# A change to a kernel

A Trainium2 kernel in raw Bass for eight cores. Each change is traced through the code before it is run; then its result is given, and at the end why.

## The inputs

From the reference program:

~~~python
D_MODEL = 2048
BATCH = 2
SEQ = 4096
DEPTH = 4
DEC_BATCH = 8
DEC_SEQ = 16
PAST_LEN = 4096
CHUNK = 64
CONV_DIM = D_MODEL // 4
CONV_WIDTH = 31
SWA_HEAD_DIM = 64
SWA_DIM = D_MODEL // 2
SWA_HEADS = SWA_DIM // SWA_HEAD_DIM
SWA_KV_HEADS = 2
SWA_GROUP = SWA_HEADS // SWA_KV_HEADS
SWA_KV_DIM = SWA_KV_HEADS * SWA_HEAD_DIM
WINDOW = 128
WIN_CHUNKS = WINDOW // CHUNK
MEM_TOKENS = 256
MEM_HEADS = 4
MEM_DIM = D_MODEL // 4
MEM_HEAD_DIM = MEM_DIM // MEM_HEADS
MIX_DIM = CONV_DIM + SWA_DIM + MEM_DIM
NUM_BUCKETS = 32
MAX_DISTANCE = 128
EPS = 1e-6
NEG_INF = -1e30
SWA_SCALE = SWA_HEAD_DIM ** -0.5
MEM_SCALE = MEM_HEAD_DIM ** -0.5
IN_SPLITS = (CONV_DIM, CONV_DIM, CONV_DIM, SWA_DIM, SWA_KV_DIM, SWA_KV_DIM, SWA_DIM, MEM_DIM, MEM_DIM)
IN_DIM = sum(IN_SPLITS)
def setup_inputs(seed: int = 0) -> dict:
    key = jax.random.key(seed)
    ks = jax.random.split(key, 24)
    f32 = jnp.float32
    n = lambda k, s: jax.random.normal(k, s, f32)
    n_win = min(WINDOW, PAST_LEN)
    return {
        "x_prompt": n(ks[0], (BATCH, SEQ, D_MODEL)),
        "x_sample": n(ks[1], (DEC_BATCH, DEC_SEQ, D_MODEL)),
        "mem_prompt": n(ks[2], (BATCH, MEM_TOKENS, D_MODEL)),
        "cache_swa_k": n(ks[3], (DEPTH, DEC_BATCH, n_win, SWA_KV_HEADS, SWA_HEAD_DIM)),
        "cache_swa_v": n(ks[4], (DEPTH, DEC_BATCH, n_win, SWA_KV_HEADS, SWA_HEAD_DIM)),
        "cache_conv": 0.5 * n(ks[5], (DEPTH, DEC_BATCH, CONV_WIDTH - 1, CONV_DIM)),
        "cache_mem_k": n(ks[6], (DEPTH, DEC_BATCH, MEM_TOKENS, MEM_HEADS, MEM_HEAD_DIM)),
        "cache_mem_v": n(ks[7], (DEPTH, DEC_BATCH, MEM_TOKENS, MEM_HEADS, MEM_HEAD_DIM)),
        "norm_g": 1.0 + 0.02 * n(ks[8], (DEPTH, D_MODEL)),
        "w_in": n(ks[9], (DEPTH, D_MODEL, IN_DIM)) * D_MODEL ** -0.5,
        "conv_w": n(ks[10], (DEPTH, CONV_WIDTH, CONV_DIM)) * CONV_WIDTH ** -0.5,
        "conv_b": 0.02 * n(ks[11], (DEPTH, CONV_DIM)),
        "conv_ln_g": 1.0 + 0.02 * n(ks[12], (DEPTH, CONV_DIM)),
        "conv_ln_b": 0.02 * n(ks[13], (DEPTH, CONV_DIM)),
        "w_pw": n(ks[14], (DEPTH, CONV_DIM, CONV_DIM)) * CONV_DIM ** -0.5,
        "b_pw": 0.02 * n(ks[15], (DEPTH, CONV_DIM)),
        "swa_sinks": n(ks[16], (DEPTH, SWA_HEADS)),
        "mem_norm_g": 1.0 + 0.02 * n(ks[17], (DEPTH, D_MODEL)),
        "w_mem_kv": n(ks[18], (DEPTH, D_MODEL, 2 * MEM_DIM)) * D_MODEL ** -0.5,
        "rel_bias": 0.5 * n(ks[19], (NUM_BUCKETS, SWA_HEADS)),
        "w_out": n(ks[20], (DEPTH, MIX_DIM, D_MODEL)) * MIX_DIM ** -0.5,
        "final_norm_g": 1.0 + 0.02 * n(ks[21], (D_MODEL,)),
    }
~~~

## The kernel

This version passes the check below. Parts that the changes do not touch are left out, as marked.

~~~python
import numpy as np
from contextlib import ExitStack
import concourse.bass as bass
import concourse.mybir as mybir
from concourse.bass_utils import run_bass_kernel_spmd
F32 = mybir.dt.float32
BF16 = mybir.dt.bfloat16
U8 = mybir.dt.uint8
ALU = mybir.AluOpType
AF = mybir.ActivationFunctionType
AX = mybir.AxisListType
L = 4
D = 2048
KC = 16
TW = 1536
TWS = TW + 16
NCH = 38
NPAR = 172
EPS = 1e-6
NEG = -1e30
NSLOT = 6
def prepare(x_prompt, x_sample, mem_prompt, cache_swa_k, cache_swa_v, cache_conv, cache_mem_k,
# ... lines 23 to 60 left out
    def pc(v, n):
        return np.asarray(v, np.float32).reshape(n, 128).T
# ... lines 63 to 75 left out
    def t5_np(rel):
        half, exact = 16, 8
        side = np.where(rel > 0, half, 0)
        n = np.abs(rel)
        nf = np.maximum(n, 1).astype(np.float32)
        large = exact + (np.log(nf / np.float32(exact)) / np.float32(np.log(128 / 8)) * np.float32(half - exact)).astype(np.int32)
        large = np.minimum(large, half - 1)
        return side + np.where(n < exact, n, large)
# ... lines 84 to 127 left out
def kernel(**inputs):
    in_maps = prepare(**inputs)
    nc = build_program()
    res = run_bass_kernel_spmd(nc, in_maps, core_ids=list(range(8)))
    return assemble(res.results)
# ... lines 133 to 159 left out
def main_start(l):
    return 128 * (l + 1)
def thirds(t0, parts):
    n = (TW - t0) // 64
    out = []
    for i in range(parts):
        k = n // parts + (1 if i < n % parts else 0)
        out.append((t0, 64 * k + (16 if i == parts - 1 else 0)))
        t0 += 64 * k
    return out
def main_tiles(l):
    return thirds(main_start(l), 3)
def key_tiles(l):
    return thirds(128 * l, 4 if l == 0 else 3)
def glu_tiles(l):
    t = main_tiles(l)
    if l == 0:
        return [(96, 512), (608, 480), (1088, 464)]
    return [(t[0][0] - 32, t[0][1] + 32)] + t[1:]
def value_groups(l):
    j = list(range(l, 12)) + ["s"]
    return [j[i:i + 4] for i in range(0, len(j), 4)]
def tiles_of(l, m):
    return glu_tiles(l) if m < 8 else main_tiles(l)
def kind_of(m):
    return "val" if m < 4 else "glu" if m < 8 else "gate" if m < 12 or 22 <= m < 30 or m >= 34 else "q" if m < 22 else "cq"
def gate_slot(m):
    return m - 8 if m < 12 else m - 18 if m < 30 else m - 22
def swa_items(l):
    return [(c, half) for c in range(2 * (l + 1), 24) for half in range(2)] + [("s", 0)]
def mem_items(l):
    return list(range(l + 1, 12)) + ["s"]
def unit(m, i):
    return ("in", m, i)
def out_units():
    return [(m, i) for m in range(12) for i in range(3)] + [(m, i) for i in range(3) for m in range(12, 16)]
# ... lines 196 to 210 left out
        st += [("key", 0), ("vtok", 0), ("key", 1), ("key", 2)] + [("vtok", g) for g in range(1, len(value_groups(l)))]
# ... lines 212 to 265 left out
PLAN = [(l,) + s for l in range(L) for s in plan(l)]
def blocks_of(s):
    l, kind = s[0], s[1]
# ... lines 269 to 281 left out
def final_key(s):
    l, kind = s[0], s[1]
    return ("mv", l, 1) if kind == "mv" else (kind, l) + s[2:]
def ring_table():
    order, last = [], {}
    for n, s in enumerate(PLAN):
        for b in blocks_of(s):
            if b not in last:
                order.append(b)
            last[b] = n
    return order, {k: (i % NSLOT, i // NSLOT) for i, k in enumerate(order)}, last
def attention_numbers():
    no = {}
    for s in PLAN:
        if s[1] in ("qk", "mqk"):
            no[(s[1], s[0], s[2])] = len(no)
    return no
ATT = attention_numbers()
# ... lines 300 to 303 left out
    def take(key, bank):
        table[key] = (bank, held[bank])
        held[bank] += 1
    def rotate(key, name, banks):
        take(key, banks[rr[name] % len(banks)])
        rr[name] += 1
    for s in PLAN:
        l, kind = s[0], s[1]
        if kind in ("key", "vtok", "in", "mk", "conv", "out"):
# ... lines 313 to 321 left out
        elif kind in ("qk", "mqk"):
# ... lines 323 to 340 left out
        elif kind in ("rstd", "fin"):
# ... lines 342 to 346 left out
        l, kind = s[0], s[1]
# ... lines 348 to 358 left out
NORM_ORDER = list(range(12)) + ["s"]
def place(parts, limit):
    off, out = 0, {}
    for name, shape, dt in parts:
        nb = int(np.prod(shape[1:])) * (2 if dt == BF16 else 4)
        off = (off + 63) // 64 * 64
        out[name] = (off, nb, shape, dt)
        off += nb
    assert off <= limit, (off, limit)
    return out
RQ, RU, RD, RK, RP = 22784, 12416, 15872, 6208, 10240
PARTS = {
# ... lines 371 to 391 left out
NXO = 6
NTH = 2
def build_program():
    nc = bass.Bass("TRN2", target_bir_lowering=False)
    with ExitStack() as es:
        build_body(nc, es)
    mybir.codegen_inst_isa_subclasses(nc)
    return nc
def build_body(nc, es):
    def din(name, shape):
        return nc.dram_tensor(name, list(shape), F32, kind="ExternalInput").ap()
    def dout(name, shape):
        return nc.dram_tensor(name, list(shape), F32, kind="ExternalOutput").ap()
# ... lines 405 to 415 left out
    xscr = nc.dram_tensor("xscr", [128, KC, TWS], F32).ap()
    def sb(name, shape, dt):
        return es.enter_context(nc.sbuf_tensor(name, list(shape), dt))
# ... lines 419 to 421 left out
    rq = sb("rq", [128, RQ], U8)
    ru = sb("ru", [128, RU], U8)
    rd = sb("rd", [128, RD], U8)
    rk = sb("rk", [128, RK], U8)
    rp = sb("rp", [128, RP], U8)
    th = [sb("th%d" % i, [128, 512], F32) for i in range(NTH)]
    mkT = sb("mkT", [128, 4, 256], BF16)
    mvb = sb("mvb", [128, 2, 512], BF16)
    cmkb = sb("cmkb", [128, 4, 256], BF16)
    cmvb = sb("cmvb", [128, 2, 512], BF16)
    wpw = sb("wpw", [128, 4, 512], BF16)
    ksT = sb("ksT", [128, 144], BF16)
    cvb = sb("cvb", [128, 128], BF16)
    vstok = sb("vstok", [16, 128], BF16)
    identb = sb("identb", [128, 128], BF16)
    mhalf = sb("mhalf", [128, 1], F32)
    onesr = sb("onesr", [1, 128], BF16)
    maskr = sb("maskr_s", [1, 384], BF16)
    onesdiv = sb("onesdiv", [128, 128], BF16)
    onesD = sb("onesD", [128, 128], BF16)
    onesD32 = sb("onesD32", [128, 128], F32)
    par = [sb("par%d" % i, [128, NPAR], F32) for i in range(2)]
    hpar = sb("hpar", [128, 12], F32)
    fpar = sb("fpar", [128, 16], F32)
    snk = sb("snk", [128, L, 10], F32)
    nsink = sb("nsink", [128, L, 10], F32)
    memr = sb("memr", [128, 256], F32)
    nm = [sb("nm%d" % i, [128, 4], F32) for i in range(2)]
    den = [sb("den%d" % i, [128, 4], F32) for i in range(2)]
    rden = [sb("rden%d" % i, [128, 4], F32) for i in range(2)]
    usT = sb("usT", [128, 4, 46], BF16)
# ... lines 453 to 458 left out
    psb = [es.enter_context(nc.psum_tensor("ps%d" % i, [128, 512], F32)) for i in range(8)]
    def carve(region, part, name):
        off, nb, shape, dt = PARTS[part][name]
        ap = region[:, off:off + nb].bitcast(dt)
        return ap.rearrange("p (a b) -> p a b", a=shape[1]) if len(shape) == 3 else ap
    qT = carve(rq, "q", "qT"); cvo = carve(rq, "cvo", "cvo")
    uT = carve(ru, "u", "uT")
    bias = carve(rd, "swa", "bias"); bias_s = carve(rd, "swa", "bias_s")
# ... lines 467 to 470 left out
    rst = carve(rd, "kv", "rst")
# ... lines 472 to 480 left out
    rs = carve(rp, "xn2", "rs")
# ... lines 482 to 492 left out
    def memnT(l):
        return memnT0 if l == 0 else memnT_later
    def mst(target, k):
        return mst_first[k % 2] if target == 0 else mst_later[k % 2]
    def acc(l):
        return acc_f if l + 1 == L else acc_l
    def xfin(m):
        return xf_lo[:, m, :] if m < 12 else xf_hi[:, m - 12, :]
    sem = lambda name: es.enter_context(nc.semaphore(name))
    ps_full = [sem("ps_full%d" % i) for i in range(8)]
    ps_free = [sem("ps_free%d" % i) for i in range(8)]
    w_land = [sem("w_land%d" % i) for i in range(NSLOT)]
    const_land = sem("const_land"); cast_land = sem("cast_land"); ones_set = sem("ones_set")
    par_land = sem("par_land"); cache_land = sem("cache_land"); cc_land = sem("cc_land"); bias_land = sem("bias_land")
    xn_land = [sem("xn_land%d" % i) for i in range(3)]
    norm_sq = sem("norm_sq"); norm_rs = sem("norm_rs"); norm_done = sem("norm_done")
    mst_land = [sem("mst_land%d" % i) for i in range(2)]
    msq_set = sem("msq_set"); msq_mm = sem("msq_mm"); memr_set = sem("memr_set"); mem_set = sem("mem_set")
    mv_part = sem("mv_part"); kv_st = [sem("kv_st%d" % i) for i in range(2)]; kvb_set = sem("kvb_set")
    th_set = sem("th_set"); ln_out = sem("ln_out")
    key_st = sem("key_st"); u_set = sem("u_set"); u_scaled = sem("u_scaled"); us_old = sem("us_old"); us_new = sem("us_new")
    conv_st = sem("conv_st"); cache_st = sem("cache_st")
    nsink_set = sem("nsink_set"); nm_set = sem("nm_set"); p_exp = sem("p_exp"); r_set = sem("r_set"); p_nrm = sem("p_nrm")
    pv_half = sem("pv_half"); dg_set = sem("dg_set"); sink_col = sem("sink_col")
    cbb_set = sem("cbb_set"); sqb_set = sem("sqb_set"); m2_set = sem("m2_set"); var_set = sem("var_set")
    lnr_set = sem("lnr_set"); cen_set = sem("cen_set"); cvn_set = sem("cvn_set"); hpar_set = sem("hpar_set"); pw_done = sem("pw_done")
    xo_land = [sem("xo_land%d" % i) for i in range(NXO)]
    xo_st = [sem("xo_st%d" % i) for i in range(NXO)]
    xo_got = sem("xo_got"); sq_add = sem("sq_add"); rstd_set = sem("rstd_set"); h_scaled = sem("h_scaled")
    y_set = sem("y_set"); y_st = sem("y_st")
    bank = bank_table()
    ring_order, slot, last_step = ring_table()
    th_no, th_end = th_table()
    xo_order = [(l, m, i) for l in range(L) for m, i in out_units()]
    xo_no = {k: i for i, k in enumerate(xo_order)}
    add_no = {k: i for i, k in enumerate(k for k in xo_order if k[1] > 0)}
    mst_order = [s for s in PLAN if s[1] in ("msq", "mem")]
    mst_no = {s: i for i, s in enumerate(mst_order)}
    mem_no = {k: i for i, k in enumerate((l, b) for l in range(L) for b in range(len(mem_items(l))))}
    exp_order = [no for k, no in ATT.items() if k[0] == "qk"]
# ... lines 533 to 536 left out
    def wait_full(e, key):
        b, k = bank[key]
        e.wait_ge(ps_full[b], k + 1)
        return psb[b]
    def wait_freed(e, key):
        b, k = bank[key]
        e.wait_ge(ps_free[b], k + 1)
    def freed(key):
        return ps_free[bank[key][0]]
    def scaled_tiles(l, upto):
        return 3 * (l - 1) + sum(1 for t0, n in key_tiles(l) if t0 < upto)
    def swa_first(l):
        return ATT[("qk", l, 0)]
    def swa_keys(l, a):
        c = swa_items(l)[a][0]
        t = c // 2
        return (t - 1, t, 0) if c % 2 == 0 else (t, t - 1, 64)
    def pv_wait(e, no):
        l, kind, a = ATT_ITEMS[no]
        if kind == "mqk":
            wait_full(e, ("mo", l, a))
        else:
            c, half = swa_items(l)[a]
            if c != "s" and half == 0:
                e.wait_ge(pv_half, half_no[(l, c)] + 1)
            else:
                wait_full(e, ("o", l, c))
    ATT_ITEMS = [(k[1], k[0], k[2]) for k in ATT]
    half_no = {k: i for i, k in enumerate((l, c) for l in range(L) for c in range(2 * (l + 1), 24))}
    exp_no = {no: i for i, no in enumerate(exp_order)}
    def exp_count(no):
        return exp_no[no] + 1
    with nc.Block() as block:
        @block.gpsimd
        def _(e):
            def fetch(n):
                key = ring_order[n]
                kind, l, m = key
                s, k = slot[key]
                if n >= NSLOT:
                    old = ring_order[n - NSLOT]
                    if old[0] == "mv" and old[2] < 3:
                        e.wait_ge(mv_part, 3 * old[1] + old[2] + 1)
                    else:
                        b, u = bank[final_key(PLAN[last_step[old]])]
                        e.wait_ge(ps_full[b], u + 1)
                src = {"in": w_in_d, "wo": w_out_d, "mk": w_mk_d, "mv": w_mv_d}[kind]
                e.dma_start(out=ring[s][:, :], in_=src[l, m]).then_inc(w_land[s], 16)
            def caches(l):
                e.dma_start(out=ksT[:, 0:128], in_=ckT_d[l]).then_inc(cache_land, 16)
                e.dma_start(out=cvb[:], in_=cv_d[l]).then_inc(cache_land, 16)
                e.dma_start(out=cmkb[:], in_=cmkT_d[l]).then_inc(cache_land, 16)
                e.dma_start(out=cmvb[:], in_=cmv_d[l]).then_inc(cache_land, 16)
                e.dma_start(out=wpw[:], in_=w_pw_d[l].rearrange("p (m f) -> p m f", m=4)).then_inc(cache_land, 16)
# ... lines 591 to 596 left out
            for n in range(NSLOT, len(ring_order)):
                after.setdefault(last_step[ring_order[n - NSLOT]], []).append(n)
            for i, s in enumerate(PLAN):
                l, kind = s[0], s[1]
                if kind == "out" and s[2] > 0:
                    m, t = s[2], s[3]
                    t0, n = main_tiles(l)[t]
                    a0 = t0 - main_start(l)
                    r = add_no[(l, m, t)]
                    e.wait_ge(xo_got, xo_no[(l, m, t)] + 1)
                    if m > 1:
                        e.wait_ge(sq_add, add_no[(l, m - 1, t)] + 1)
                    e.tensor_tensor(out=acc(l)[:, a0:a0 + n], in0=acc(l)[:, a0:a0 + n], in1=sqt[r % 2][:, 0:n], op=ALU.add).then_inc(sq_add, 1)
                elif kind == "in" and s == (0, "in", 14, 2):
                    caches(0)
                elif kind == "norm":
                    n = 16 if s[2] == "s" else 128
                    wait_freed(e, ("norm", l, s[2]))
                    e.tensor_tensor(out=rs[:, 0:n], in0=rs[:, 0:n], in1=mhalf[:].to_broadcast([128, n]), op=ALU.pow).then_inc(norm_rs, 1)
                elif kind == "msq" and s[2] == 3:
                    wait_freed(e, ("msq", l))
                    e.tensor_tensor(out=memr[:], in0=memr[:], in1=mhalf[:].to_broadcast([128, 256]), op=ALU.pow).then_inc(memr_set, 1)
                elif kind == "lnb":
                    n = main_tiles(l)[s[2]][1]
                    wait_freed(e, ("sq", l, s[2]))
                    e.tensor_tensor(out=var[:, 0:n], in0=var[:, 0:n], in1=mhalf[:].to_broadcast([128, n]), op=ALU.pow).then_inc(lnr_set, 1)
                elif kind in ("rstd", "fin"):
                    p = l - 1 if kind == "rstd" and s[2] == 2 else l
                    t0, n = main_tiles(p)[s[2]]
                    a0 = t0 - main_start(p)
                    wait_freed(e, (kind, l, s[2]))
                    e.tensor_tensor(out=rst[:, a0:a0 + n], in0=rst[:, a0:a0 + n], in1=mhalf[:].to_broadcast([128, n]), op=ALU.pow).then_inc(rstd_set, 1)
                elif kind == "pw" and s[2] == 2 and l + 1 < L:
                    wait_full(e, ("pw", l, 2, 3))
                    caches(l + 1)
                for n in after.get(i, ()):
                    fetch(n)
        @block.sync
        def _(e):
            e.dma_start(out=par[0][:], in_=params_d[0]).then_inc(par_land, 16)
            def load_norm(j):
                k = NORM_ORDER.index(j)
                if k >= 3:
                    e.wait_ge(norm_done, k - 2)
                if j == "s":
                    e.dma_start(out=xn[k % 3][:, :, 0:16], in_=xT_d[:, :, TW:TWS]).then_inc(xn_land[k % 3], 16)
                else:
                    e.dma_start(out=xn[k % 3], in_=xT_d[:, :, j * 128:(j + 1) * 128]).then_inc(xn_land[k % 3], 16)
            def load_mem(s):
                k = mst_no[s]
                q = s[2]
                if k >= 2:
                    p = mst_order[k - 2]
                    if p[1] == "msq":
                        e.wait_ge(msq_set, p[2] + 1)
                    else:
                        e.wait_ge(mem_set, 4 * p[3] + p[2] + 1)
                target = 0 if s[1] == "msq" else s[3]
                e.dma_start(out=mst(target, k), in_=memT_d[:, 4 * q:4 * q + 4, :]).then_inc(mst_land[k % 2], 16)
            def stored(l):
                for i in range(NXO):
                    n = sum(1 for k in range(len(xo_order)) if k % NXO == i and xo_order[k][0] < l)
                    if n:
                        e.wait_ge(xo_st[i], 16 * n)
            def load_xo(k):
                l, m, i = xo_order[k]
                t0, n = main_tiles(l)[i]
                if k >= NXO and xo_order[k - NXO][0] + 1 < L:
                    e.wait_ge(xo_st[k % NXO], 16 * (k // NXO))
                    e.wait_ge(xo_got, k - NXO + 1)
                elif k >= NXO:
                    wait_freed(e, ("out",) + xo_order[k - NXO])
                src = xT_d if l == 0 else xscr
                e.dma_start(out=xo[k % NXO][:, 0:n], in_=src[:, m, t0:t0 + n]).then_inc(xo_land[k % NXO], 16)
# ... lines 671 to 677 left out
            for s in PLAN:
# ... lines 679 to 693 left out
                elif kind == "mv":
# ... lines 695 to 700 left out
                    if l == 0:
                        e.wait_ge(norm_done, len(NORM_ORDER))
                    else:
                        e.wait_ge(h_scaled, 3 * l)
                    e.wait_ge(kvb_set, 6 * (l + 1))
                    e.wait_ge(kv_st[0], 48 * (l + 1))
                    e.wait_ge(kv_st[1], 48 * (l + 1))
                    e.dma_start(out=bias.rearrange("p a b -> p (a b)"), in_=bias_d).then_inc(bias_land, 16)
                    e.dma_start(out=bias_s.rearrange("p a b -> p (a b)"), in_=bias_s_d).then_inc(bias_land, 16)
                elif kind == "key" and s[2] == len(key_tiles(l)) - 1:
# ... lines 711 to 752 left out
        def _(e):
            def begin(key):
                b, k = bank[key]
                if k:
                    e.wait_ge(ps_free[b], k)
                return psb[b]
            def full(key):
                return ps_full[bank[key][0]]
            def weights(b):
                s, k = slot[b]
                e.wait_ge(w_land[s], 16 * (k + 1))
                return ring[s]
            e.wait_ge(ones_set, 1)
            e.wait_ge(cast_land, 32)
            for s in PLAN:
                l, kind = s[0], s[1]
                if kind == "norm":
# ... lines 770 to 773 left out
                    for c in range(KC):
                        mm = e.matmul(ps[:, 0:n], lhsT=onesD[:], rhs=sqn[:, c, 0:n], start=(c == 0), stop=(c == KC - 1))
                    mm.then_inc(full(("norm", l, j)), 1)
                elif kind == "msq":
                    q = s[2]
# ... lines 779 to 784 left out
                    if q == 3:
                        mm.then_inc(full(("msq", l)), 1)
                    else:
                        mm.then_inc(msq_mm, 1)
# ... lines 789 to 849 left out
                        wait_freed(e, ("key", l, len(key_tiles(l)) - 1))
# ... lines 851 to 974 left out
                elif kind == "lna":
                    i = s[2]
                    n = main_tiles(l)[i][1]
                    e.wait_ge(cbb_set, 3 * l + i + 1)
                    ps = begin(("mean", l, i))
                    for c in range(4):
                        mm = e.matmul(ps[:, 0:n], lhsT=onesdiv[:], rhs=cbb[i % 2][:, c, 0:n], start=(c == 0), stop=(c == 3))
                    mm.then_inc(full(("mean", l, i)), 1)
                    e.wait_ge(sqb_set, 3 * l + i + 1)
                    ps = begin(("sq", l, i))
                    for c in range(4):
                        mm = e.matmul(ps[:, 0:n], lhsT=onesdiv[:], rhs=sqb[:, c, 0:n], start=(c == 0), stop=(c == 3))
                    mm.then_inc(full(("sq", l, i)), 1)
                elif kind == "pw":
                    i = s[2]
# ... lines 990 to 993 left out
                    for m in range(4):
                        ps = begin(("pw", l, i, m))
                        for kc in range(4):
                            mm = e.matmul(ps[:, 0:n], lhsT=wpw[:, m, kc * 128:(kc + 1) * 128], rhs=cbb[i % 2][:, kc, 0:n], start=(kc == 0), stop=(kc == 3))
                        mm.then_inc(full(("pw", l, i, m)), 1)
                elif kind == "out":
                    m, i = s[2], s[3]
# ... lines 1001 to 1011 left out
                elif kind in ("rstd", "fin"):
# ... lines 1013 to 1017 left out
                    ps = begin((kind, l, i))
                    e.matmul(ps[:, 0:n], lhsT=onesD32[:], rhs=acc(p)[:, a0:a0 + n], start=True, stop=True).then_inc(full((kind, l, i)), 1)
        @block.scalar
        def _(e):
            def th_buffer(no):
                if no >= NTH:
                    old = th_end[no - NTH]
                    if old[0] == "ln":
                        e.wait_ge(ln_out, 12 * old[1] + 4 * old[2] + old[3] + 1)
                    else:
                        wait_freed(e, old)
                return th[no % NTH]
            for s in PLAN:
                l, kind = s[0], s[1]
                P_ = par[l % 2]
                if kind == "norm":
                    j = s[2]
                    k = NORM_ORDER.index(j)
                    n = 16 if j == "s" else 128
                    e.wait_ge(xn_land[k % 3], 16 * (k // 3 + 1))
                    if k > 0:
                        wait_full(e, ("norm", l, NORM_ORDER[k - 1]))
                    e.activation(out=sqn[:, :, 0:n], in_=xn[k % 3][:, :, 0:n], func=AF.Square).then_inc(norm_sq, 1)
                elif kind == "msq":
                    q, k = s[2], mst_no[s]
                    e.wait_ge(mst_land[k % 2], 16 * (k // 2 + 1))
                    if q > 0:
                        e.wait_ge(msq_mm, q)
                    e.activation(out=sqm[:], in_=mst(0, k)[:], func=AF.Square).then_inc(msq_set, 1)
                elif kind == "mk":
                    key = ("mk", l, s[2])
                    ps = wait_full(e, key)
                    if s[2] >= 2:
                        e.wait_ge(kv_st[s[2] % 2], 16 * (3 * l + 1))
                        e.wait_ge(kvb_set, 6 * l + s[2] - 1)
                    e.activation(out=kvs[s[2] % 2][:, 0:256], in_=ps[:, 0:256], func=AF.Copy).then_inc(freed(key), 1)
                elif kind == "mv":
                    for mt in range(2):
                        key = ("mv", l, mt)
                        ps = wait_full(e, key)
                        e.wait_ge(kv_st[mt], 16 * (3 * l + 2))
                        e.wait_ge(kvb_set, 6 * l + mt + 3)
                        e.activation(out=kvs[mt][:, :], in_=ps[:, :], func=AF.Copy).then_inc(freed(key), 1)
                elif kind == "key":
                    i = s[2]
# ... lines 1063 to 1065 left out
                    if t0 + n == TWS:
# ... lines 1067 to 1070 left out
                        e.activation(out=k32, in_=ps[:, n - 144:n], func=AF.Copy)
                        e.activation(out=ksT[:, 128:144], in_=ps[:, n - 16:n], func=AF.Copy).then_inc(freed(key), 1)
                    else:
                        e.activation(out=kT[:, t0:t0 + n], in_=ps[:, 0:n], func=AF.Copy).then_inc(freed(key), 1)
                elif kind == "vtok":
                    g = value_groups(l)[s[2]]
# ... lines 1077 to 1088 left out
                    if g[-1] == "s":
                        x = len(whole)
                        e.activation(out=vstok[:], in_=ps[0:16, x * 128:(x + 1) * 128], func=AF.Copy)
                        mm = e.activation(out=vs32[:], in_=ps[0:16, x * 128:(x + 1) * 128], func=AF.Copy)
                    mm.then_inc(freed(key), 1)
                elif kind == "in":
                    m, i = s[2], s[3]
# ... lines 1096 to 1098 left out
                    if what == "q":
# ... lines 1100 to 1104 left out
                        if i == 2:
                            mm = e.activation(out=qT[:, 11264 + g * 16:11280 + g * 16], in_=ps[:, np_:n], func=AF.Copy, scale=0.125)
                        mm.then_inc(freed(key), 1)
                    elif what == "cq":
                        ps = wait_full(e, key)
                        e.activation(out=cqT[:, m - 30, t0 - 128:t0 - 128 + n], in_=ps[:, 0:n], func=AF.Copy, scale=128 ** -0.5).then_inc(freed(key), 1)
                    elif what == "glu":
                        x = th_buffer(th_no[s])
                        ps = wait_full(e, key)
                        e.activation(out=x[:, 0:n], in_=ps[:, 0:n], func=AF.Tanh, scale=0.5).then_inc(freed(key), 1)
                        if m == 4 and i == 0:
                            e.wait_ge(cc_land, 16 * (l + 1))
                            e.activation(out=usT[:, :, 0:30], in_=cc32[:, :, :], func=AF.Copy, scale=2.0).then_inc(us_old, 1)
                    elif what == "gate":
                        x = th_buffer(th_no[s])
                        ps = wait_full(e, key)
                        e.activation(out=x[:, 0:n], in_=ps[:, 0:n], func=AF.Tanh, scale=0.5).then_inc(th_set, 1)
                elif kind == "qk":
                    no = ATT[("qk", l, s[2])]
# ... lines 1124 to 1143 left out
                elif kind in ("tp", "mtp"):
# ... lines 1145 to 1151 left out
                    if kind == "mtp":
                        n = 16 if mem_items(l)[a] == "s" else 128
                        e.activation(out=x[:, 0:8 * n], in_=ps[:, 0:8 * n], func=AF.Copy).then_inc(freed(key), 1)
                    elif swa_items(l)[a][0] == "s":
                        e.activation(out=x[:, 0:256], in_=ps[:, 0:256], func=AF.Copy)
                        e.activation(out=x[0:16, 512:768], in_=ps[0:16, 512:768], func=AF.Copy).then_inc(freed(key), 1)
                    else:
                        o = swa_keys(l, a)[2]
                        e.activation(out=x[:, 0:512], in_=ps[:, 0:512], func=AF.Copy)
                        e.activation(out=x[o:o + 64, 512:1024], in_=ps[o:o + 64, 512:1024], func=AF.Copy).then_inc(freed(key), 1)
                elif kind == "mqk":
                    no = ATT[("mqk", l, s[2])]
# ... lines 1164 to 1168 left out
                    for hp in range(2):
# ... lines 1170 to 1172 left out
                        for h in (2 * hp, 2 * hp + 1):
                            mm = e.activation(out=pb[no % 3][0:n, h, :], in_=ps[0:n, (h % 2) * 256:(h % 2) * 256 + 256], func=AF.Exp,
                                              bias=nm[no % 2][0:n, h:h + 1], accum_out=den[no % 2][0:n, h:h + 1])
                        mm.then_inc(freed(key), 1)
                elif kind == "conv":
                    c, i = s[2], s[3]
                    t0, n = main_tiles(l)[i]
                    key = ("conv", l, c, i)
                    ps = wait_full(e, key)
                    e.activation(out=cvo[:, c, t0 - 128:t0 - 128 + n], in_=ps[:, 0:n], func=AF.Identity, bias=P_[:, 32 + c:33 + c], scale=0.5).then_inc(freed(key), 1)
                elif kind == "lna":
                    i = s[2]
                    t0, n = main_tiles(l)[i]
                    wait_freed(e, ("conv", l, 3, i))
                    if i > 0:
                        wait_full(e, ("sq", l, i - 1))
                    e.activation(out=sqb[:, :, 0:n], in_=cvo[:, :, t0 - 128:t0 - 128 + n], func=AF.Square).then_inc(sqb_set, 1)
                    ps = wait_full(e, ("mean", l, i))
                    e.activation(out=mean[i % 2][:, 0:n], in_=ps[:, 0:n], func=AF.Copy).then_inc(freed(("mean", l, i)), 1)
                elif kind == "lnb":
                    i = s[2]
                    t0, n = main_tiles(l)[i]
                    e.wait_ge(hpar_set, l + 1)
                    e.wait_ge(cvn_set, 3 * l + i + 1)
                    for c in range(4):
                        x = th_buffer(th_no[s + (c,)])
                        z = cvo[:, c, t0 - 128:t0 - 128 + n]
                        e.activation(out=x[:, 0:n], in_=z, func=AF.Tanh, scale=hpar[:, c:c + 1], bias=hpar[:, 4 + c:5 + c])
                        e.activation(out=z, in_=z, func=AF.Identity, scale=P_[:, 36 + c:37 + c], bias=P_[:, 40 + c:41 + c]).then_inc(th_set, 1)
                elif kind == "pw":
                    i = s[2]
                    n = main_tiles(l)[i][1]
                    for m in range(4):
                        key = ("pw", l, i, m)
                        k = 12 * l + 4 * i + m
                        ps = wait_full(e, key)
                        if k >= 2:
                            e.wait_ge(pw_done, k - 1)
                        e.activation(out=sqt[k % 2][:, 0:n], in_=ps[:, 0:n], func=AF.Identity, scale=0.25, bias=hpar[:, 8 + m:9 + m]).then_inc(freed(key), 1)
                elif kind == "out":
                    m, i = s[2], s[3]
# ... lines 1214 to 1220 left out
                        e.wait_ge(par_land, 16 * (l + 2))
                        e.activation(out=hT[:, m, t0:t0 + n], in_=x[:, 0:n], func=AF.Copy, scale=par[(l + 1) % 2][:, m:m + 1])
                    if m > 0:
                        r = add_no[(l, m, i)]
                        if r >= 2:
                            e.wait_ge(sq_add, r - 1)
                    dst = acc(l)[:, a0:a0 + n] if m == 0 else sqt[r % 2][:, 0:n]
                    if l + 1 < L:
                        e.activation(out=dst, in_=x[:, 0:n], func=AF.Square).then_inc(xo_got, 1)
                    else:
                        np_ = n - 16 if i == 2 else n
                        mm = e.activation(out=dst[:, 0:np_], in_=xfin(m)[:, t0 - 512:t0 - 512 + np_], func=AF.Square)
                        if i == 2:
                            mm = e.activation(out=dst[:, np_:n], in_=xsf[:, m, :], func=AF.Square)
                        mm.then_inc(xo_got, 1)
        @block.vector
        def _(e):
            e.memset(mhalf[:], -0.5)
            e.memset(onesr[:], 1.0)
            e.memset(onesdiv[:], 1.0 / 512)
            e.memset(onesD[:], 1.0 / 2048)
            e.memset(onesD32[:], 1.0 / 2048).then_inc(ones_set, 1)
            e.wait_ge(const_land, 32)
            e.tensor_scalar(out=nsink[:], in0=snk[:], scalar1=-1.0, scalar2=None, op0=ALU.mult).then_inc(nsink_set, 1)
            e.wait_ge(nsink_set, 1)
            for s in PLAN:
                l, kind = s[0], s[1]
                P_ = par[l % 2]
                if kind == "norm":
                    j = s[2]
                    k = NORM_ORDER.index(j)
                    t0, n = (TW, 16) if j == "s" else (128 * j, 128)
                    key = ("norm", l, j)
                    ps = wait_full(e, key)
                    if k > 0:
                        e.wait_ge(norm_done, k)
                    e.tensor_scalar(out=rs[:, 0:n], in0=ps[:, 0:n], scalar1=EPS, scalar2=None, op0=ALU.add).then_inc(freed(key), 1)
                    e.wait_ge(par_land, 16)
                    e.wait_ge(xn_land[k % 3], 16 * (k // 3 + 1))
                    e.wait_ge(norm_rs, k + 1)
                    for c in range(KC):
                        mm = e.scalar_tensor_tensor(out=hT[:, c, t0:t0 + n], in0=xn[k % 3][:, c, 0:n], scalar=P_[:, c:c + 1], in1=rs[:, 0:n], op0=ALU.mult, op1=ALU.mult)
                    mm.then_inc(norm_done, 1)
                elif kind == "msq" and s[2] == 3:
                    ps = wait_full(e, ("msq", l))
                    e.tensor_scalar(out=memr[:], in0=ps[:, 0:256], scalar1=EPS, scalar2=None, op0=ALU.add).then_inc(freed(("msq", l)), 1)
                elif kind == "mem":
                    q, target, k = s[2], s[3], mst_no[s]
                    e.wait_ge(par_land, 16 * (target + 1))
                    e.wait_ge(mst_land[k % 2], 16 * (k // 2 + 1))
                    e.wait_ge(memr_set, 1)
                    for c in range(4):
                        mm = e.scalar_tensor_tensor(out=memnT(target)[:, 4 * q + c, :], in0=mst(target, k)[:, c, :], scalar=par[target % 2][:, 16 + 4 * q + c:17 + 4 * q + c],
                                                    in1=memr[:], op0=ALU.mult, op1=ALU.mult)
                    mm.then_inc(mem_set, 1)
                elif kind == "mk":
                    h = s[2]
                    wait_freed(e, ("mk", l, h))
                    e.tensor_copy(out=mkT[:, h, :], in_=kvs[h % 2][:, 0:256]).then_inc(kvb_set, 1)
                elif kind == "mv":
                    for mt in range(2):
                        wait_freed(e, ("mv", l, mt))
                        e.tensor_copy(out=mvb[:, mt, :], in_=kvs[mt][:, :]).then_inc(kvb_set, 1)
                    e.wait_ge(par_land, 16 * (l + 1))
                    e.tensor_scalar(out=hpar[:], in0=P_[:, 36:48], scalar1=0.5, scalar2=None, op0=ALU.mult).then_inc(hpar_set, 1)
                elif kind == "in":
                    m, i = s[2], s[3]
# ... lines 1288 to 1290 left out
                    if what == "val":
# ... lines 1292 to 1295 left out
                        if i == 2:
                            if m == 0:
                                e.wait_ge(key_st, 64 * (l + 1))
                            e.scalar_tensor_tensor(out=u2[:, m, :], in0=x[:, n - 46:n], scalar=1.0, in1=ps[:, n - 46:n], op0=ALU.add, op1=ALU.mult).then_inc(u_set, 1)
                        e.scalar_tensor_tensor(out=uT[:, m, t0:t0 + n], in0=x[:, 0:n], scalar=1.0, in1=ps[:, 0:n], op0=ALU.add, op1=ALU.mult).then_inc(freed(key), 1)
                        if m == 3 and i == 2:
                            e.wait_ge(u_set, 4 * l + 4)
                            e.tensor_scalar(out=u32[:], in0=u2[:], scalar1=0.5, scalar2=None, op0=ALU.mult).then_inc(u_scaled, 1)
                            e.tensor_copy(out=usT[:, :, 30:46], in_=u2[:, :, 30:46]).then_inc(us_new, 1)
                    elif what == "gate":
# ... lines 1306 to 1308 left out
                        e.scalar_tensor_tensor(out=gy[:, gate_slot(m), t0 - 128:t0 - 128 + n], in0=x[:, 0:n], scalar=1.0, in1=ps[:, 0:n],
                                               op0=ALU.add, op1=ALU.mult).then_inc(freed(key), 1)
                elif kind == "qk":
                    no = ATT[("qk", l, s[2])]
# ... lines 1313 to 1323 left out
                    for kv in range(2):
                        key = ("qk", l, s[2], kv)
                        ps = wait_full(e, key)
                        if c == "s":
                            e.tensor_tensor_reduce(out=x[:, kv, 0:144], in0=ps[:, 0:144], in1=bias_s[:, kv, :], scale=-1.0, scalar=nsink[:, l, 8 + kv:9 + kv],
                                                   op0=ALU.add, op1=ALU.min, accum_out=nm[no % 2][:, kv:kv + 1]).then_inc(freed(key), 1)
                        else:
                            for p in range(2):
                                y = half * 4 + kv * 2 + p
                                mm = e.tensor_tensor_reduce(out=x[:, kv * 2 + p, 0:192], in0=ps[:, p * 256:p * 256 + 192], in1=bias[:, y, :], scale=-1.0,
                                                            scalar=nsink[:, l, y:y + 1], op0=ALU.add, op1=ALU.min,
                                                            accum_out=nm[no % 2][:, kv * 2 + p:kv * 2 + p + 1])
                            mm.then_inc(freed(key), 1)
                elif kind == "nrm":
                    no = ATT[("qk", l, s[2])]
# ... lines 1339 to 1347 left out
                elif kind == "pv":
                    c, half = swa_items(l)[s[2]]
                    if c == "s" or half == 1:
# ... lines 1351 to 1355 left out
                        gd = gy[:, 4:12, t:t + n]
                        e.tensor_tensor(out=gd, in0=ps[:, 0:8 * n].rearrange("p (g i) -> p g i", g=8), in1=gd, op=ALU.mult).then_inc(freed(key), 1)
                elif kind == "mqk":
                    no = ATT[("mqk", l, s[2])]
# ... lines 1360 to 1375 left out
                elif kind == "mpv":
# ... lines 1377 to 1382 left out
                    gd = gy[:, 12:16, t:t + n]
                    e.tensor_tensor(out=gd, in0=ps[:, 0:4 * n].rearrange("p (h i) -> p h i", h=4), in1=gd, op=ALU.mult).then_inc(freed(key), 1)
                elif kind == "dg":
                    c = s[2]
# ... lines 1387 to 1392 left out
                    e.tensor_tensor(out=dgs[c % 2], in0=identb[:].unsqueeze(1).to_broadcast([128, 31, 128]),
                                    in1=P_[:, 48 + c * 31:48 + (c + 1) * 31].unsqueeze(2).to_broadcast([128, 31, 128]), op=ALU.mult).then_inc(dg_set, 1)
                elif kind == "lna":
                    i = s[2]
# ... lines 1397 to 1401 left out
                    if i == 2:
                        wait_full(e, ("pw", l, 0, 3))
                    wait_freed(e, ("conv", l, 3, i))
                    e.tensor_copy(out=cbb[i % 2][:, :, 0:n], in_=cvo[:, :, t0 - 128:t0 - 128 + n]).then_inc(cbb_set, 1)
                elif kind == "lnb":
                    i = s[2]
# ... lines 1408 to 1411 left out
                    wait_freed(e, ("mean", l, i))
                    e.tensor_tensor(out=var[:, 0:n], in0=mn, in1=mn, op=ALU.mult).then_inc(m2_set, 1)
                    ps = wait_full(e, ("sq", l, i))
                    e.wait_ge(m2_set, q + 1)
                    e.scalar_tensor_tensor(out=var[:, 0:n], in0=ps[:, 0:n], scalar=EPS, in1=var[:, 0:n], op0=ALU.add, op1=ALU.subtract).then_inc(freed(("sq", l, i)), 1)
                    e.wait_ge(cbb_set, q + 1)
                    e.wait_ge(sqb_set, q + 1)
                    e.tensor_tensor(out=z, in0=z, in1=mn.unsqueeze(1).to_broadcast([128, 4, n]), op=ALU.subtract).then_inc(cen_set, 1)
                    e.wait_ge(lnr_set, q + 1)
                    e.wait_ge(cen_set, q + 1)
                    e.tensor_tensor(out=z, in0=z, in1=var[:, 0:n].unsqueeze(1).to_broadcast([128, 4, n]), op=ALU.mult).then_inc(cvn_set, 1)
                    for c in range(4):
                        x = th[th_no[s + (c,)] % NTH]
                        e.wait_ge(th_set, th_count[s + (c,)])
                        e.scalar_tensor_tensor(out=cbb[i % 2][:, c, 0:n], in0=x[:, 0:n], scalar=1.0, in1=z[:, c, :], op0=ALU.add, op1=ALU.mult).then_inc(ln_out, 1)
                elif kind == "pw":
                    i = s[2]
                    t0, n = main_tiles(l)[i]
                    wait_freed(e, ("in", l, 11, i))
                    for m in range(4):
                        k = 12 * l + 4 * i + m
                        wait_freed(e, ("pw", l, i, m))
                        gd = gy[:, m, t0 - 128:t0 - 128 + n]
                        e.tensor_tensor(out=gd, in0=sqt[k % 2][:, 0:n], in1=gd, op=ALU.mult).then_inc(pw_done, 1)
                elif kind == "out":
# ... lines 1437 to 1440 left out
                    x = xo[k % NXO]
                    ps = wait_full(e, key)
                    e.wait_ge(xo_land[k % NXO], 16 * (k // NXO + 1))
                    if l + 1 < L:
                        e.tensor_tensor(out=x[:, 0:n], in0=ps[:, 0:n], in1=x[:, 0:n], op=ALU.add).then_inc(freed(key), 1)
                    else:
                        np_ = n - 16 if i == 2 else n
                        if i == 2:
                            e.tensor_tensor(out=xsf[:, m, :], in0=ps[:, np_:n], in1=x[:, np_:n], op=ALU.add)
                        e.tensor_tensor(out=xfin(m)[:, t0 - 512:t0 - 512 + np_], in0=ps[:, 0:np_], in1=x[:, 0:np_], op=ALU.add).then_inc(freed(key), 1)
                elif kind == "rstd":
                    i = s[2]
                    p = l - 1 if i == 2 else l
                    t0, n = main_tiles(p)[i]
                    a0 = t0 - main_start(p)
                    key = ("rstd", l, i)
                    ps = wait_full(e, key)
                    e.tensor_scalar(out=rst[:, a0:a0 + n], in0=ps[:, 0:n], scalar1=EPS, scalar2=None, op0=ALU.add).then_inc(freed(key), 1)
                    e.wait_ge(rstd_set, 3 * p + i + 1)
                    e.wait_ge(xo_got, xo_no[(p, KC - 1, i)] + 1)
                    e.tensor_tensor(out=hT[:, :, t0:t0 + n], in0=hT[:, :, t0:t0 + n],
                                    in1=rst[:, a0:a0 + n].unsqueeze(1).to_broadcast([128, KC, n]), op=ALU.mult).then_inc(h_scaled, 1)
                elif kind == "fin":
                    i = s[2]
                    t0, n = main_tiles(l)[i]
                    a0 = t0 - main_start(l)
                    key = ("fin", l, i)
                    ps = wait_full(e, key)
                    e.tensor_scalar(out=rst[:, a0:a0 + n], in0=ps[:, 0:n], scalar1=EPS, scalar2=None, op0=ALU.add).then_inc(freed(key), 1)
                elif kind == "y":
                    m = s[2]
                    if m == 0:
                        e.wait_ge(rstd_set, 3 * L)
                        wait_freed(e, ("out", l, 15, 2))
                        e.wait_ge(xo_got, len(xo_order))
                        for c in range(KC):
                            mm = e.scalar_tensor_tensor(out=xsf[:, c, :], in0=xsf[:, c, :], scalar=fpar[:, c:c + 1], in1=rst[:, 1024:1040], op0=ALU.mult, op1=ALU.mult)
                        mm.then_inc(y_set, 1)
                    e.scalar_tensor_tensor(out=xfin(m), in0=xfin(m), scalar=fpar[:, m:m + 1], in1=rst[:, 0:1024], op0=ALU.mult, op1=ALU.mult).then_inc(y_set, 1)
~~~

## The check

Each version is built for the chip and then run in the instruction-level simulator with its race detector on. The run must end, and the outputs must be finite and agree with the reference within bounds. A version can fail by a data race, a semaphore race, a deadlock, NaN or inf, wrong values, a read of memory that it has not written, or a refusal by the build. The simulator fills memory that was never written with NaN and refuses most reads of bytes that still belong to an earlier tile.

## Change 1, to the kernel above

~~~diff
--- before.py
+++ after.py
@@ -434,7 +434,6 @@
     cvb = sb("cvb", [128, 128], BF16)
     vstok = sb("vstok", [16, 128], BF16)
     identb = sb("identb", [128, 128], BF16)
-    mhalf = sb("mhalf", [128, 1], F32)
     onesr = sb("onesr", [1, 128], BF16)
     maskr = sb("maskr_s", [1, 384], BF16)
     onesdiv = sb("onesdiv", [128, 128], BF16)
@@ -514,7 +513,7 @@
     conv_st = sem("conv_st"); cache_st = sem("cache_st")
     nsink_set = sem("nsink_set"); nm_set = sem("nm_set"); p_exp = sem("p_exp"); r_set = sem("r_set"); p_nrm = sem("p_nrm")
     pv_half = sem("pv_half"); dg_set = sem("dg_set"); sink_col = sem("sink_col")
-    cbb_set = sem("cbb_set"); sqb_set = sem("sqb_set"); m2_set = sem("m2_set"); var_set = sem("var_set")
+    cbb_set = sem("cbb_set"); sqb_set = sem("sqb_set"); m2_set = sem("m2_set"); lnv_set = sem("lnv_set")
     lnr_set = sem("lnr_set"); cen_set = sem("cen_set"); cvn_set = sem("cvn_set"); hpar_set = sem("hpar_set"); pw_done = sem("pw_done")
     xo_land = [sem("xo_land%d" % i) for i in range(NXO)]
     xo_st = [sem("xo_st%d" % i) for i in range(NXO)]
@@ -609,26 +608,6 @@
                     e.tensor_tensor(out=acc(l)[:, a0:a0 + n], in0=acc(l)[:, a0:a0 + n], in1=sqt[r % 2][:, 0:n], op=ALU.add).then_inc(sq_add, 1)
                 elif kind == "in" and s == (0, "in", 14, 2):
                     caches(0)
-                elif kind == "norm":
-                    n = 16 if s[2] == "s" else 128
-                    wait_freed(e, ("norm", l, s[2]))
-                    e.tensor_tensor(out=rs[:, 0:n], in0=rs[:, 0:n], in1=mhalf[:].to_broadcast([128, n]), op=ALU.pow).then_inc(norm_rs, 1)
-                elif kind == "msq" and s[2] == 3:
-                    wait_freed(e, ("msq", l))
-                    e.tensor_tensor(out=memr[:], in0=memr[:], in1=mhalf[:].to_broadcast([128, 256]), op=ALU.pow).then_inc(memr_set, 1)
-                elif kind == "lnb":
-                    n = main_tiles(l)[s[2]][1]
-                    wait_freed(e, ("sq", l, s[2]))
-                    e.tensor_tensor(out=var[:, 0:n], in0=var[:, 0:n], in1=mhalf[:].to_broadcast([128, n]), op=ALU.pow).then_inc(lnr_set, 1)
-                elif kind in ("rstd", "fin"):
-                    p = l - 1 if kind == "rstd" and s[2] == 2 else l
-                    t0, n = main_tiles(p)[s[2]]
-                    a0 = t0 - main_start(p)
-                    wait_freed(e, (kind, l, s[2]))
-                    e.tensor_tensor(out=rst[:, a0:a0 + n], in0=rst[:, a0:a0 + n], in1=mhalf[:].to_broadcast([128, n]), op=ALU.pow).then_inc(rstd_set, 1)
-                elif kind == "pw" and s[2] == 2 and l + 1 < L:
-                    wait_full(e, ("pw", l, 2, 3))
-                    caches(l + 1)
                 for n in after.get(i, ()):
                     fetch(n)
         @block.sync
@@ -1038,12 +1017,25 @@
                     if k > 0:
                         wait_full(e, ("norm", l, NORM_ORDER[k - 1]))
                     e.activation(out=sqn[:, :, 0:n], in_=xn[k % 3][:, :, 0:n], func=AF.Square).then_inc(norm_sq, 1)
+                    key = ("norm", l, j)
+                    ps = wait_full(e, key)
+                    if k > 0:
+                        e.wait_ge(norm_done, k)
+                    e.activation(out=rs[:, 0:n], in_=ps[:, 0:n], func=AF.Ln, bias=EPS).then_inc(freed(key), 1)
+                    wait_freed(e, key)
+                    e.activation(out=rs[:, 0:n], in_=rs[:, 0:n], func=AF.Exp, scale=-0.5).then_inc(norm_rs, 1)
                 elif kind == "msq":
                     q, k = s[2], mst_no[s]
                     e.wait_ge(mst_land[k % 2], 16 * (k // 2 + 1))
                     if q > 0:
                         e.wait_ge(msq_mm, q)
                     e.activation(out=sqm[:], in_=mst(0, k)[:], func=AF.Square).then_inc(msq_set, 1)
+                    if q == 3:
+                        key = ("msq", l)
+                        ps = wait_full(e, key)
+                        e.activation(out=memr[:], in_=ps[:, 0:256], func=AF.Ln, bias=EPS).then_inc(freed(key), 1)
+                        wait_freed(e, key)
+                        e.activation(out=memr[:], in_=memr[:], func=AF.Exp, scale=-0.5).then_inc(memr_set, 1)
                 elif kind == "mk":
                     key = ("mk", l, s[2])
                     ps = wait_full(e, key)
@@ -1192,6 +1184,10 @@
                 elif kind == "lnb":
                     i = s[2]
                     t0, n = main_tiles(l)[i]
+                    wait_freed(e, ("sq", l, i))
+                    e.activation(out=var[:, 0:n], in_=var[:, 0:n], func=AF.Ln).then_inc(lnv_set, 1)
+                    e.wait_ge(lnv_set, 3 * l + i + 1)
+                    e.activation(out=var[:, 0:n], in_=var[:, 0:n], func=AF.Exp, scale=-0.5).then_inc(lnr_set, 1)
                     e.wait_ge(hpar_set, l + 1)
                     e.wait_ge(cvn_set, 3 * l + i + 1)
                     for c in range(4):
@@ -1233,9 +1229,18 @@
                         if i == 2:
                             mm = e.activation(out=dst[:, np_:n], in_=xsf[:, m, :], func=AF.Square)
                         mm.then_inc(xo_got, 1)
+                elif kind in ("rstd", "fin"):
+                    i = s[2]
+                    p = l - 1 if kind == "rstd" and i == 2 else l
+                    t0, n = main_tiles(p)[i]
+                    a0 = t0 - main_start(p)
+                    key = (kind, l, i)
+                    ps = wait_full(e, key)
+                    e.activation(out=rst[:, a0:a0 + n], in_=ps[:, 0:n], func=AF.Ln, bias=EPS).then_inc(freed(key), 1)
+                    wait_freed(e, key)
+                    e.activation(out=rst[:, a0:a0 + n], in_=rst[:, a0:a0 + n], func=AF.Exp, scale=-0.5).then_inc(rstd_set, 1)
         @block.vector
         def _(e):
-            e.memset(mhalf[:], -0.5)
             e.memset(onesr[:], 1.0)
             e.memset(onesdiv[:], 1.0 / 512)
             e.memset(onesD[:], 1.0 / 2048)
@@ -1250,20 +1255,12 @@
                     j = s[2]
                     k = NORM_ORDER.index(j)
                     t0, n = (TW, 16) if j == "s" else (128 * j, 128)
-                    key = ("norm", l, j)
-                    ps = wait_full(e, key)
-                    if k > 0:
-                        e.wait_ge(norm_done, k)
-                    e.tensor_scalar(out=rs[:, 0:n], in0=ps[:, 0:n], scalar1=EPS, scalar2=None, op0=ALU.add).then_inc(freed(key), 1)
                     e.wait_ge(par_land, 16)
                     e.wait_ge(xn_land[k % 3], 16 * (k // 3 + 1))
                     e.wait_ge(norm_rs, k + 1)
                     for c in range(KC):
                         mm = e.scalar_tensor_tensor(out=hT[:, c, t0:t0 + n], in0=xn[k % 3][:, c, 0:n], scalar=P_[:, c:c + 1], in1=rs[:, 0:n], op0=ALU.mult, op1=ALU.mult)
                     mm.then_inc(norm_done, 1)
-                elif kind == "msq" and s[2] == 3:
-                    ps = wait_full(e, ("msq", l))
-                    e.tensor_scalar(out=memr[:], in0=ps[:, 0:256], scalar1=EPS, scalar2=None, op0=ALU.add).then_inc(freed(("msq", l)), 1)
                 elif kind == "mem":
                     q, target, k = s[2], s[3], mst_no[s]
                     e.wait_ge(par_land, 16 * (target + 1))
@@ -1453,20 +1450,10 @@
                     p = l - 1 if i == 2 else l
                     t0, n = main_tiles(p)[i]
                     a0 = t0 - main_start(p)
-                    key = ("rstd", l, i)
-                    ps = wait_full(e, key)
-                    e.tensor_scalar(out=rst[:, a0:a0 + n], in0=ps[:, 0:n], scalar1=EPS, scalar2=None, op0=ALU.add).then_inc(freed(key), 1)
                     e.wait_ge(rstd_set, 3 * p + i + 1)
                     e.wait_ge(xo_got, xo_no[(p, KC - 1, i)] + 1)
                     e.tensor_tensor(out=hT[:, :, t0:t0 + n], in0=hT[:, :, t0:t0 + n],
                                     in1=rst[:, a0:a0 + n].unsqueeze(1).to_broadcast([128, KC, n]), op=ALU.mult).then_inc(h_scaled, 1)
-                elif kind == "fin":
-                    i = s[2]
-                    t0, n = main_tiles(l)[i]
-                    a0 = t0 - main_start(l)
-                    key = ("fin", l, i)
-                    ps = wait_full(e, key)
-                    e.tensor_scalar(out=rst[:, a0:a0 + n], in0=ps[:, 0:n], scalar1=EPS, scalar2=None, op0=ALU.add).then_inc(freed(key), 1)
                 elif kind == "y":
                     m = s[2]
                     if m == 0:
~~~

### Trace

1. Hunks in the diff's order.
 - SBUF: the `mhalf` tensor [128, 1] F32 goes.
 - Semaphores: `var_set` becomes `lnv_set`, so the count is unchanged.
 - GpSimd: the branches `norm`, `msq`, `lnb`, `rstd`/`fin` go, and so does `elif kind == "pw" and s[2] == 2 and l + 1 < L`. Touched: `rs`, `memr`, `var`, `rst`, `norm_rs`, `memr_set`, `lnr_set`, `rstd_set`, and the call `caches(l + 1)` with `cache_land`.
 - ScalarE `norm`: Ln from PSUM into `rs`, then Exp in place.
 - ScalarE `msq`: the same on `memr` when q is 3.
 - ScalarE `lnb`: Ln and Exp in place on `var`, with `lnv_set` between.
 - ScalarE `rstd`/`fin`: a new branch on `rst`.
 - VectorE: the `mhalf` memset goes, and so do the PSUM reads with `op0=ALU.add` of EPS for `norm`, `msq`, `rstd`, `fin`.

2. Removed names. The printed uses of `mhalf` are its tensor, its memset and four pow operations, all removed. `var_set` has no printed use besides its creation. Some lines are left out, so a hidden use cannot be excluded, but no printed line keeps either name.

3. `norm`, first trip. k=0, l=0: ScalarE runs Square, increments `norm_sq`, then waits full on ("norm", 0, 0). TensorE's matmuls read `sqn` and the last increments that full. Does ScalarE now wait on something that needs a later ScalarE instruction? From ScalarE the 16 matmuls need only `sqn`, so no. Ln writes `rs` and increments `freed(key)`; `wait_freed(e, key)` holds the Exp until that Ln completes. The Exp raises `norm_rs` to 1, and VectorE's `e.wait_ge(norm_rs, k + 1)` asks for 1.

4. `norm`, middle and last. k=5: Square waits for the full of trip 4. Before overwriting `rs`, ScalarE waits `norm_done` at 5, raised by VectorE's last multiply of trip 4. VectorE trip 5 then needs `norm_rs` 6, which this Exp supplies. k=12 ("s"): n=16, `norm_done` 12, `norm_rs` 13. No cycle, and the old reads of `rs` finish before the new write. Bank release stays one increment per key, now from ScalarE.

5. `msq`. For q = 0, 1, 2 only the Square runs. At q=3, TensorE's increment is on full(("msq", l)); ScalarE waits it, Ln writes 256 columns of `memr`, the freed wait separates it from Exp, and Exp raises `memr_set` to 1. VectorE `mem` waits `memr_set` at 1. The read `ps[:, 0:256]` is the width `memr` holds. Closed by `e.wait_ge(memr_set, 1)`.

6. `lnb`. VectorE writes `var` as mean squared, waits `m2_set`, then writes E[z²]+EPS minus it and increments the freed of ("sq", l, i). ScalarE waits that freed, runs Ln, increments `lnv_set`. For l=0, i=0 the wait is 1; for l=1, i=1 it is 5; for l=3, i=2 it is 12, against one increment per trip. Exp raises `lnr_set`, which VectorE waits at `q + 1`; VectorE then normalises and raises `cvn_set`, which ScalarE waits afterwards. VectorE reaches `lnr_set` without needing ScalarE's Tanh of this trip. Next trip's `var` write by VectorE follows its own read and also its wait for the Exp. No cycle and no unordered access shows.

7. `rstd`/`fin`. ScalarE computes p, t0, n, a0 as VectorE does and waits full on the key before writing `rst`. Could it overwrite bytes of `rd` that VectorE still reads, such as `bias`? The full comes from the matmul over `acc(p)`, whose contributions come from ScalarE's out squares; those follow VectorE's out additions, later in VectorE's queue than the `qk` reads. The TensorE waits (lines 1013 to 1017) are left out, so the last link is unseen. `rstd_set` gains one per tile in the previous order: p=0, i=0 waits 1; p=3, i=2 brings 12, and `y` asks `3 * L` = 12. In place Exp waits for Ln by `wait_freed`.

8. Operand legality. `bias=EPS` is a float rather than a [128, 1] operand. The Trainium skill's ScalarE page on activation LUTs lets the bias be an immediate or a per-partition pointer, and ScalarE may read PSUM and write SBUF. How the builder lowers a float bias of 1e-6 is not shown, since every printed tensor bias is an access pattern; that is an open risk, not a finding. Ln and Exp exist as functions; `natural_log_exp_and_others` holds both. Arguments are positive through EPS, so exp(-0.5 ln v) gives the same quantity as the pow to the page's accuracy.

9. The `pw` branch on GpSimd. The removed lines are `wait_full(e, ("pw", l, 2, 3))` and `caches(l + 1)`. Is the next layer's cache load issued elsewhere? `caches(l)` is a local function of the GpSimd block. The remaining printed call is `caches(0)` under `s == (0, "in", 14, 2)`. Lines 591 to 596 are left out, but they are before the change too, where loading there would double the layers' loads, while the removed branch existed to issue l+1 = 1, 2, 3.

10. Follow the consequence. Each call starts five printed DMAs, on `ksT`, `cvb`, `cmkb`, `cmvb`, `wpw`, each adding 16 to `cache_land`. Before: 80 after layer 0's call, then 160, 240, 320. After: 80 and no further. The waits on `cache_land` are on left out lines. A consumer in layer 1 reads a fresh `wpw`, for instance the `pw` matmul with `lhsT=wpw[:, m, kc * 128:(kc + 1) * 128]`. In the passing code that load is counted on `cache_land`, so any wait for it there must be above 80; the same pattern is printed for `cc_land` as `16 * (l + 1)`. With the count held at 80, that wait is never met.

11. What stops then. In layer 1, TensorE (or whichever engine holds the wait) stalls; ps_full of later keys never rises, and GpSimd, ScalarE and VectorE stall behind it. Were a wait somehow met at 80, layer 1 would use layer 0's caches and pointwise weights, giving finite wrong values; a race-free passing version makes that unlikely.

12. Weighing. The rewritten norms close: the riskiest is ScalarE's write of `rs`, closed by `e.wait_ge(norm_done, k)`. The certain fault is the lost `caches(l + 1)`, met in layer 1 on every schedule, as a wait whose increments are gone. A refusal of `bias=EPS` by the builder would come earlier but is supported by no printed line. The forecast is a hang.

Verdict before the run: it deadlocks (chance of passing: 3 in 100).

### Result

The version deadlocked.

~~~text
DeadlockException: Deadlock detected!
simulate(): machine quiescent with 5 timeline(s) still parked — deadlock:
  Core 0: PE is stuck at I-10589 (EventSemaphore, just before kernel.py:836): cache_land (Sem126) is 80 and must be >= 160. Everything found on this core that adds to it has run; PL I-63 (DMACopy, kernel.py:589) is the last in program order.
  Core 0: SP is stuck at I-1416 (EventSemaphore, just after kernel.py:700): ps_full1 (Sem101) is 95 and must be >= 101. PE I-10675 (Matmult, kernel.py:824) would add 1, but comes 86 instructions after I-10589, where PE is stuck; 145 more instructions would add to it.
  Core 0: PL is stuck at I-396 (EventSemaphore, just before kernel.py:583): ps_full1 (Sem101) is 95 and must be >= 96. PE I-10675 (Matmult, kernel.py:824) would add 1, but comes 86 instructions after I-10589, where PE is stuck; 145 more instructions would add to it.
  Core 0: DVE is stuck at I-30082 (EventSemaphore, just before kernel.py:1325): ps_full3 (Sem103) is 107 and must be >= 108. PE I-10590 (Matmult, kernel.py:836) would add 1, but comes 1 instruction after I-10589, where PE is stuck; 109 more instructions would add to it.
  Core 0: ACT is stuck at I-24773 (EventSemaphore, just before kernel.py:1128): ps_free3 (Sem111) is 107 and must be >= 108. DVE I-33250 (ISA, kernel.py:1325) would add 1, but comes 2 instructions after I-30082, where DVE is stuck; 109 more instructions would add to it.
~~~

## Trying a fix

Steps 9 to 11 found it: PE's `cache_land` is 80 and must be >= 160, and PL I-63 at line 589, in layer 0's `caches(0)`, is its last adder. The repair must restore `caches(l + 1)` behind the `pw` wait, without the pow branches.

~~~diff
--- before.py
+++ after.py
@@ -609,4 +609,7 @@
                 elif kind == "in" and s == (0, "in", 14, 2):
                     caches(0)
+                elif kind == "pw" and s[2] == 2 and l + 1 < L:
+                    wait_full(e, ("pw", l, 2, 3))
+                    caches(l + 1)
                 for n in after.get(i, ()):
                     fetch(n)
~~~

The three restored calls bring `cache_land` to 160, 240 and 320, each after the full of ("pw", l, 2, 3), so TensorE has finished with `wpw` before it is rewritten. No tensor or semaphore is added. Layer 0 already ran through the new norm and layer norm code. The remaining risk is ScalarE's write of `rst` in `rd` and the `fin` path, whose TensorE waits are left out; their order likely holds through `acc`. A pass is likely. Chance of passing: 90 in 100.

The patched version passed the check.

The pass confirms that the restored calls supply the counts that layers 1 to 3 wait for, and that the rest of the change runs with them; the patched version was not run on a chip. The patch cures the fault and gives up nothing of the move to ScalarE, since the restored arm held no pow. The forecast's word on the order of `rst` was a guess at left-out lines; the detector reported no race there.

## Why change 1 failed

A wait for at least a count is met only if the program issues enough increments; the rule comes from the code and the message. Before the change, the deleted arm issued the loads for layers 1 to 3, and its wait on `("pw", l, 2, 3)` kept each reload of `wpw` behind the layer's last `pw` matmul.

On a chip. The failing version would hang too (not run): the Trainium skill's page on debugging hangs names an unsatisfiable semaphore wait as a usual cause.

The trace in hindsight. The trace's forecast of a hang was right. Step 10 decided it and holds: 80 after `caches(0)`, nothing later, a layer 1 wait above 80.

Steps 9 and 10 rested on left-out lines: whether the gap before the GpSimd loop loads later layers, and the `cache_land` waits. The result settles both. Step 8 left `bias=EPS` open: the build did not refuse it, and the patched version keeps it and passed with its outputs within bounds. The link that step 7 could not see, TensorE's waits before the `acc` matmul, raised no race in that run either; from that matmul to the write of `rst` the order is printed, in ScalarE's `wait_full(e, key)`.

To carry over. When a change moves work off an engine and deletes a run of branches there, check each deleted branch for DMA issues and increments unrelated to the move, and total what still adds to each semaphore against its later waits.
